# A change to a kernel

A Trainium2 kernel in raw Bass. Each change is traced through the code before it is run; then its result is given, and at the end why.

## The inputs

From the reference program:

~~~python
D_MODEL = 1024
BATCH = 1
SEQ = 256
DEPTH = 1
N_MEM = 256
D_LRU = D_MODEL // 2
LRU_BLOCKS = 8
LRU_BLOCK_DIM = D_LRU // LRU_BLOCKS
CONV_WIDTH = 4
LRU_C = 8.0
D_ATTN = D_MODEL - D_LRU
ATTN_HEADS = 8
ATTN_HEAD_DIM = D_ATTN // ATTN_HEADS
MOBA_BLOCK = 256
MOBA_TOPK = 3
MOBA_Q_CHUNK = 16
D_IN = 2 * D_LRU + 3 * D_ATTN
CROSS_HEADS = 4
CROSS_HEAD_DIM = D_MODEL // CROSS_HEADS
PEER_KEYS = 128
PEER_EXPERTS = PEER_KEYS * PEER_KEYS
PEER_HEADS = 8
PEER_TOPK = 16
PEER_QDIM = 256
PEER_HALF = PEER_QDIM // 2
PEER_TOKEN_CHUNK = 128
PEER_V_SCALE = 0.5
EPS = 1e-6
NEG = -1e30
kernel_name = "hymba_rglru_moba_peer_block"
_drawn_inputs = setup_inputs
def setup_inputs(seed: int = 0) -> dict:
    key = jax.random.key(seed)
    ks = jax.random.split(key, 32)
    def normal(k, shape, scale):
        return jax.random.normal(k, shape, jnp.float32) * scale
    def gain(k, shape):
        return 1.0 + normal(k, shape, 0.02)
    L = DEPTH
    u_a = jax.random.uniform(ks[8], (L, D_LRU), jnp.float32, minval=0.9, maxval=0.999)
    p_a = u_a ** (1.0 / LRU_C)
    lru_lambda = jnp.log(p_a) - jnp.log1p(-p_a)
    return {
        "x": normal(ks[0], (BATCH, SEQ, D_MODEL), 1.0),
        "mem": normal(ks[1], (BATCH, N_MEM, D_MODEL), 1.0),
        "ln_mix_g": gain(ks[2], (L, D_MODEL)),
        "w_in": normal(ks[3], (L, D_MODEL, D_IN), D_MODEL ** -0.5),
        "conv_w": normal(ks[4], (L, CONV_WIDTH, D_LRU), CONV_WIDTH ** -0.5),
        "conv_b": normal(ks[5], (L, D_LRU), 0.01),
        "lru_wa": normal(ks[6], (L, LRU_BLOCKS, LRU_BLOCK_DIM, LRU_BLOCK_DIM), LRU_BLOCK_DIM ** -0.5),
        "lru_ba": normal(ks[7], (L, D_LRU), 0.01),
        "lru_wx": normal(ks[9], (L, LRU_BLOCKS, LRU_BLOCK_DIM, LRU_BLOCK_DIM), LRU_BLOCK_DIM ** -0.5),
        "lru_bx": normal(ks[10], (L, D_LRU), 0.01),
        "lru_lambda": lru_lambda,
        "gn_lru_g": gain(ks[11], (L, D_LRU)),
        "gn_attn_g": gain(ks[12], (L, D_ATTN)),
        "w_out": normal(ks[13], (L, D_MODEL, D_MODEL), D_MODEL ** -0.5),
        "ln_cross_g": gain(ks[14], (L, D_MODEL)),
        "ln_mem_g": gain(ks[15], (L, D_MODEL)),
        "w_cq": normal(ks[16], (L, D_MODEL, D_MODEL), D_MODEL ** -0.5),
        "w_ck": normal(ks[17], (L, D_MODEL, D_MODEL), D_MODEL ** -0.5),
        "w_cv": normal(ks[18], (L, D_MODEL, D_MODEL), D_MODEL ** -0.5),
        "w_co": normal(ks[19], (L, D_MODEL, D_MODEL), D_MODEL ** -0.5),
        "ln_ffn_g": gain(ks[20], (L, D_MODEL)),
        "peer_wq": normal(ks[21], (L, D_MODEL, PEER_HEADS * PEER_QDIM), D_MODEL ** -0.5),
        "peer_subkeys": normal(ks[22], (L, PEER_HEADS, 2, PEER_KEYS, PEER_HALF), PEER_HALF ** -0.5),
        "peer_u": normal(ks[23], (L, PEER_EXPERTS, D_MODEL), D_MODEL ** -0.5),
        "peer_v": normal(ks[24], (L, PEER_EXPERTS, D_MODEL), PEER_V_SCALE),
        "ln_final_g": gain(ks[25], (D_MODEL,)),
    }
def setup_inputs(seed=0):
    import zlib
    import numpy as np
    out = dict(_drawn_inputs(seed))
    spreads = {}
    factors = {'lru_ba': 8.0,
     'lru_bx': 6.934,
     'gn_lru_g': 2.789,
     'ln_cross_g': 7.406,
     'ln_mem_g': 6.05,
     'ln_final_g': 7.841,
     'ln_ffn_g': 8.0}
    for name, (base, spread) in spreads.items():
        noise = np.random.default_rng([zlib.crc32(name.encode()), seed]).standard_normal(out[name].shape)
        drawn = base * np.exp(spread * noise) if base else spread * noise
        out[name] = __import__('jax').numpy.asarray(drawn.astype(out[name].dtype))
    for name, factor in factors.items():
        out[name] = (out[name] * factor).astype(out[name].dtype)
    return out
~~~

## The kernel

This version passes the check below. Parts that the changes do not touch are left out, as marked.

~~~python
from contextlib import ExitStack
import concourse.bass as bass
from concourse import mybir
F32 = mybir.dt.float32
F32R = mybir.dt.float32r
U32 = mybir.dt.uint32
ALU = mybir.AluOpType
ACT = mybir.ActivationFunctionType
X = mybir.AxisListType.X
ds = bass.ds
P = 128
T, D = 256, 1024
TT, DC = T // P, D // P
LC = 4
HEADS, DH = 8, 64
CHEADS, CDH = 4, 256
PH, TOPK, KEYS = 8, 16, 128
CONV = 4
EPS = 1e-6
NEG = -1e30
LOWEST = -3.0e38
WCOL = 256
PAR = {}
# ... lines 24 to 28 left out
NPAR = _at
UNITS = ([("w_in", WCOL * i, "cols") for i in range(8)] + [("w_in", WCOL * i, "rows") for i in range(8, 10)]
# ... lines 31 to 34 left out
U_LRU, U_GATE, U_Q, U_K, U_V, U_CK, U_CV, U_OUT, U_CQ, U_CO, U_PQ = 0, 2, 4, 6, 8, 10, 14, 18, 22, 26, 30
NU = len(UNITS)
WRAW = 4
POOL_LOW = (U_CQ, U_PQ)
DVE_EVAC = set(range(U_OUT, U_CQ)) | set(range(U_CO, U_PQ))
JPB = 8
GRP = 4
def build(nc, x, mem, par, wa, wx, w, keys_t, u_t, v, g_final, out):
    ctx = ExitStack()
    with ctx:
        base = 16512
        def at(name, off, shape, dt=F32):
            return nc.alloc_sbuf_tensor_at(name, [P] + shape, dt, offset=base + off)
        def sem(name):
            return ctx.enter_context(nc.semaphore(name))
        K = 1024
        act_w = at("act_w", 0, [KEYS, T])
        xr = at("xr", 128 * K, [TT, D])
        xt = at("xt", 136 * K, [DC, 2, T], F32R)
        raw = at("raw", 152 * K, [2, 2, D])
        hl = at("hl", 168 * K, [2, 2, D], F32R)
        hl2 = at("hl2", 128 * K, [2, D], F32R)
        hl3v = at("hl3v", 136 * K, [2, D], F32R)
        oh_i1 = at("oh_i1", 136 * K, [2, GRP, P])
        gfin = at("gfin", 146 * K, [D])
        sqd = at("sqd", 140 * K, [3, GRP, P])
        fin = at("fin", 128 * K, [TT, D])
        m = 184 * K
        ident = at("ident", m, [P]); m += 512
        iota = at("iota", m, [P]); m += 512
        pars = at("pars", m, [NPAR]); m += 288
        ones = at("ones", m, [8]); m += 32
        stat = at("stat", m, [112]); m += 448
        kt3 = at("kt3", m, [3, T]); m += 3 * K
        krow = at("krow", m, [3, TT, P]); m += 3 * K
        oh_at = m
        hl3u = at("hl3u", m, [2, D], F32R)
        oh_i0 = at("oh_i0", m, [2, GRP, P])
        oh_j0 = at("oh_j0", m + 4 * K, [2, GRP, P])
        whl = at("whl", m, [4, 2, T], F32R)
        m += 8 * K
        oh_j1 = at("oh_j1", m, [2, GRP, P])
        cand = at("cand", m, [256])
        candw = at("candw", m + K, [256])
        rwork = at("rwork", m + 2 * K, [P])
        eq = at("eq", m + 2 * K + 512, [2, TOPK, TOPK])
        topv = at("topv", m + 4 * K + 512, [3, TOPK])
        topi = at("topi", m + 4 * K + 704, [3, TOPK], U32)
        posu = at("posu", m + 4 * K + 896, [2, TOPK], U32)
        posf = at("posf", m + 4 * K + 1024, [2, TOPK])
        topf = at("topf", m + 4 * K + 1152, [2, TOPK])
        m += 5 * K + 256
        mask = at("mask", m, [3 * P]); m += 1536
        assert base + m <= 229344
        wraw = at("wraw", 0, [WRAW, DC, WCOL])
        wsp = at("wsp", 32 * K, [2, 2, DC, WCOL], F32R)
        mr = at("mr", 64 * K, [TT, D])
        v_sb = at("v_sb", 64 * K, [TT, 512])
        ya = at("ya", 68 * K, [LC, T])
        memt = at("memt", 72 * K, [DC, 2, T], F32R)
        qct = at("qct", 72 * K, [DC, T])
        keys = at("keys", 80 * K, [2 * PH, KEYS])
        xs = at("xs", 88 * K, [TT, D])
        pbuf = at("pbuf", 88 * K, [2, 512])
# ... lines 99 to 104 left out
        vc = at("vc", 120 * K, [TT, D])
        srow = at("srow", 112 * K, [TT * PH, 2, KEYS])
        cx = at("cx", oh_at, [LC, T + CONV - 1])
        lru = at("lru", 152 * K, [8, LC, T])
        cv_, r_, i_, a_, th_, gel = (lru[:, k] for k in range(6))
        qt, ktt = lru[:, 6], lru[:, 7]
        def flat(ap):
            return ap.rearrange("p a b -> p (a b)")
        bank = [ctx.enter_context(nc.psum_tensor(f"bank{i}", [P, 512], F32)) for i in range(4, 8)]
        acc = ctx.enter_context(nc.psum_tensor("acc", [P, 4, 512], F32))
        SS, RS = 0, 16
        ND = 32
        SP = 48
        QS = 96
        WARM = 104
        GS = 72
# ... lines 121 to 123 left out
        s_w0, s_w0h, s_w0l, s_warm, s_yt = (sem(n) for n in ("s_w0_first", "s_w0_first_high", "s_w0_first_low", "s_warm", "s_y_tile0"))
# ... lines 125 to 136 left out
        s_cl = sem("s_cross_low")
        s_ks, s_ke, s_rt, s_ge, s_gr, s_ktr, s_kte = (sem(n) for n in (
            "s_key_scores", "s_key_rows", "s_routed", "s_gate_exp", "s_gates", "s_key_transposed", "s_key_cols"))
        s_raw = [sem(f"s_raw{i}") for i in range(2)]
        s_uh, s_ul, s_um, s_ua = (sem(n) for n in ("s_u_high", "s_u_low", "s_u_mm", "s_u_gelu"))
        s_oi, s_gi, s_dif, s_ojd, s_oja, s_sqd, s_gm, s_gw = (sem(n) for n in (
            "s_onehot_i", "s_gated_i", "s_differences", "s_onehot_j_dve", "s_onehot_j_act", "s_sq_distance", "s_route_mm", "s_route_mul"))
        s_seed = sem("s_seed")
        s_vh, s_vl, s_Wh, s_Wl, s_vm = (sem(n) for n in ("s_v_high", "s_v_low", "s_a_high", "s_a_low", "s_v_mm"))
        s_fs, s_fv, s_fd, s_fin = (sem(n) for n in ("s_fin_squares", "s_fin_var", "s_fin_dev", "s_fin"))
        def pcol(name, c, n=1):
            o = PAR[name][0] + c
            return pars[:, o:o + n]
        def rows(ap):
            return ap.rearrange("(t p) d -> p t d", p=P)
        wd = {n: a.rearrange("(c p) n -> p c n", p=P) for n, a in w.items()}
        vd = v.rearrange("(i q j) d -> q i j d", i=KEYS, j=2)
        SCB, TRB, OUB = 0, 2, 3
        def wsplit(eng, u):
            if u in POOL_LOW:
                eng.wait_ge(s_wlp, POOL_LOW.index(u) + 1)
            else:
                eng.wait_ge(s_wl, u + 1 - sum(1 for k in POOL_LOW if k < u))
        def wevac(eng, u):
            if u in (U_CQ - 1, U_PQ - 1):
                eng.wait_ge(s_res, TT if u < U_CQ else 2 * TT)
            elif u in DVE_EVAC:
                eng.wait_ge(s_wevd, sum(1 for k in DVE_EVAC - {U_CQ - 1} if k <= u))
            else:
                eng.wait_ge(s_weva, sum(1 for k in range(u + 1) if k not in DVE_EVAC))
        def norm_count(n, t):
            return TT * n + t + 1 + (n > 1)
        def eslot(k, part, second):
            return (hl[:, 0], hl[:, 1], hl2, hl3v if second else hl3u)[k][:, part]
        def oh_i(slot):
            return (oh_i0, oh_i1)[slot // 2][:, slot % 2]
        def oh_j(slot):
            return (oh_j0, oh_j1)[slot // 2][:, slot % 2]
        block = ctx.enter_context(nc.Block())
        @block.sync
        def _(sp):
            for t in range(TT):
                sp.dma_start(xr[:, t], x[P * t:P * t + P, :]).then_inc(s_x[t], 16)
            sp.dma_start(pars[:], par).then_inc(s_par, 16)
            sp.dma_start(wraw[:, 0, 0:4], wd["w_in"][:, 0:4, 0:WCOL]).then_inc(s_w0, 16)
            sp.dma_start(wraw[:, 0, 4:8], wd["w_in"][:, 4:8, 0:WCOL]).then_inc(s_wr[0], 16)
            def unit(u):
                name, c0, _ = UNITS[u]
                if u >= WRAW:
                    wsplit(sp, u - WRAW)
                sp.dma_start(wraw[:, u % WRAW], wd[name][:, :, c0:c0 + WCOL]).then_inc(s_wr[u % WRAW], 16)
            unit(1)
            sp.dma_start(mr[:], rows(mem)).then_inc(s_mem, 16)
            for u in range(2, WRAW):
                unit(u)
            sp.wait_ge(s_const, 7)
            for k, src in enumerate((wa, wx)):
                for half in range(2):
                    q = slice(64 * half, 64 * half + 64)
# ... lines 196 to 201 left out
            for q in range(2):
                sp.dma_start(raw[:, q], u_t[q]).then_inc(s_raw[q], 16)
            with sp.Fori(1, KEYS // 4) as it:
                for q in range(2):
                    sp.wait_ge(s_ul, it * 4 - 4 + 2 * q + 2)
                    sp.dma_start(raw[:, q], u_t[ds(it * 2 + q, 1)].rearrange("o p j d -> (o p) j d")).then_inc(s_raw[q], 16)
            for q in range(2):
                sp.wait_ge(s_ul, KEYS - 4 + 2 * q + 2)
                sp.dma_start(raw[:, q], vd[q]).then_inc(s_raw[q], 16)
            sp.wait_ge(s_um, KEYS)
            sp.dma_start(gfin[:], g_final.rearrange("(o d) -> o d", o=1).broadcast_to([P, D])).then_inc(s_gf, 16)
            with sp.Fori(1, KEYS // 4) as it:
                for q in range(2):
                    sp.wait_ge(s_vl, it * 4 - 4 + 2 * q + 2)
                    sp.dma_start(raw[:, q], vd[ds(it * 2 + q, 1)].rearrange("o i j d -> (o i) j d")).then_inc(s_raw[q], 16)
            for t in range(TT):
                for n in range(2):
                    sp.wait_ge(s_fin, 2 * t + n + 1)
                    sp.dma_start(out[P * t:P * t + P, 512 * n:512 * n + 512], fin[:, t, 512 * n:512 * n + 512]).then_inc(s_out, 16)
            sp.wait_ge(s_out, 2 * 16 * TT)
        @block.gpsimd
        def _(pool):
            nc.gpsimd.memset(bd[:].rearrange("p a b c -> p (a b c)"), 0.0).then_inc(s_const, 1)
            nc.gpsimd.memset(ident[:], 0.0).then_inc(s_pool, 1)
            nc.gpsimd.memset(mask[:], 0.0).then_inc(s_pool, 1)
            pool.wait_ge(s_pool, 2)
            nc.gpsimd.affine_select(out=ident[:], in_=ident[:], compare_op=ALU.not_equal, fill=1.0, base=0,
                                    pattern=[[-1, P]], channel_multiplier=1).then_inc(s_const, 1)
            nc.gpsimd.affine_select(out=mask[:, 0:P], in_=mask[:, 0:P], compare_op=ALU.is_ge, fill=NEG, base=0,
                                    pattern=[[-1, P]], channel_multiplier=1).then_inc(s_const, 1)
            nc.gpsimd.affine_select(out=mask[:, P:3 * P], in_=mask[:, P:3 * P], compare_op=ALU.is_ge, fill=NEG, base=P,
                                    pattern=[[-1, 2 * P]], channel_multiplier=1).then_inc(s_const, 1)
            nc.gpsimd.iota(iota[:], pattern=[[1, P]], base=0, channel_multiplier=0,
                           allow_small_or_imprecise_dtypes=True).then_inc(s_const, 1)
            nc.gpsimd.memset(ones[:], 1.0).then_inc(s_const, 1)
            nc.gpsimd.memset(cx[:, :, 0:CONV - 1], 0.0).then_inc(s_const, 1)
            def add(dst, src):
                return nc.gpsimd.tensor_tensor(dst, dst, src, ALU.add)
            pool.wait_ge(s_gss, 1)
            add(r_[:, 0], r_[:, 1]).then_inc(s_gad, 1)
            add(r_[:, 2], r_[:, 3]).then_inc(s_gad, 1)
            pool.wait_ge(s_gad, 2)
            add(r_[:, 0], r_[:, 2]).then_inc(s_gad, 1)
            for c in range(1, LC):
                pool.wait_ge(s_gss, 1 + c + 1)
                pool.wait_ge(s_gad, 2 + c)
                add(i_[:, 0], i_[:, c]).then_inc(s_gad, 1)
            for u in POOL_LOW:
                pool.wait_ge(s_wh, u + 1)
                nc.gpsimd.tensor_tensor(wsp[:, u % 2, 1], wraw[:, u % WRAW], wsp[:, u % 2, 0].bitcast(F32),
                                        ALU.subtract).then_inc(s_wlp, 1)
            pool.wait_ge(s_kte, 3)
            pool.wait_ge(s_um, KEYS)
            def gate_rows(g, t0, slot):
                pool.wait_ge(s_oi, g + 1)
                nc.gpsimd.tensor_tensor(oh_i(slot), oh_i(slot), kt3[:, 2, ds(t0, GRP)].unsqueeze(2).broadcast_to([P, GRP, P]),
                                        ALU.mult).then_inc(s_gi, 1)
            def differences(t0, seen=None):
                if seen is not None:
                    pool.wait_ge(s_oja, seen)
                nc.gpsimd.tensor_tensor(sqd[:, 0], kt3[:, 1, ds(t0, GRP)].unsqueeze(2).broadcast_to([P, GRP, P]),
                                        iota[:].unsqueeze(1).broadcast_to([P, GRP, P]), ALU.subtract).then_inc(s_dif, 1)
            differences(0)
            with pool.Fori(0, T // GRP // 4 - 1) as it:
                for slot in range(4):
                    gate_rows(it * 4 + slot, it * (4 * GRP) + GRP * slot, slot)
                    if slot == 1:
                        differences(it * (4 * GRP) + 4 * GRP, it * 3 + 1)
            for slot in range(4):
                g = T // GRP - 4 + slot
                gate_rows(g, GRP * g, slot)
        @block.scalar
        def _(act):
            chain = [0]
            def link(ins):
                chain[0] += 1
                ins.then_inc(s_act, 1)
                act.wait_ge(s_act, chain[0])
            def w_high(u):
                act.wait_ge(s_wr[u % WRAW], 16 * (u // WRAW + 1))
                if u >= 2:
                    act.wait_ge(s_wmm, u - 1)
                nc.scalar.activation(wsp[:, u % 2, 0], wraw[:, u % WRAW], ACT.Copy).then_inc(s_wh, 1)
            def unit(u):
                if u + 2 < NU:
                    w_high(u + 2)
                if u in DVE_EVAC:
                    return
                act.wait_ge(s_wmm, u + 1)
                dst = unit_dst(u)
                for k in range(2):
                    last = nc.scalar.activation(dst(k), acc[:, 2 * (u % 2) + k, 0:WCOL], ACT.Copy)
                last.then_inc(s_weva, 1)
            def warm_sqrt():
                nc.scalar.activation(stat[:, WARM + 1:WARM + 2], stat[:, WARM:WARM + 1], ACT.Sqrt)
            def tile_deviation(n, t):
                act.wait_ge(s_var, norm_count(n, t))
                nc.scalar.activation(stat[:, RS + 2 * n + t:RS + 2 * n + t + 1], stat[:, SS + 2 * n + t:SS + 2 * n + t + 1],
                                     ACT.Sqrt).then_inc(s_std, 1)
            def squares(n, t, src, junk):
                nc.scalar.activation(junk[:, t], src[:, t], ACT.Square,
                                     accum_out=stat[:, SS + 2 * n + t:SS + 2 * n + t + 1]).then_inc(s_sq, 1)
            def split0(c0, c1):
                return nc.scalar.activation(wsp[:, 0, 0, c0:c1], wraw[:, 0, c0:c1], ACT.Copy)
            def t_high(k, gain, dst):
                for c in range(DC):
                    if c % 2 == 0:
                        act.wait_ge(s_tr, 4 * k + c // 2 + 1)
                    nc.scalar.activation(dst[:, c, 0], bank[c // 2][:, T * (c % 2):T * (c % 2) + T], ACT.Copy,
                                         scale=pcol(gain, c)).then_inc(s_th, 1)
            def unit_dst(u):
                def cols(dst, u0):
                    return lambda k: dst[:, 2 * (u - u0) + k]
                def token_rows(dst, u0):
                    return lambda k: dst[:, k, WCOL * (u - u0):WCOL * (u - u0) + WCOL]
# ... lines 317 to 344 left out
            for mch in range(LC):
                nc.scalar.activation(cv_[:, mch], cx[:, mch, 0:T], ACT.Identity, scale=pcol("conv_w", mch),
                                     bias=pcol("conv_b", mch)).then_inc(s_cv, 1)
            t_high(1, "ln_mem", memt)
            act.wait_ge(s_spe, 1)
            nc.scalar.activation(stat[:, SP + 4:SP + 8], stat[:, SP:SP + 4], ACT.Exp, scale=-1.0).then_inc(s_spc, 1)
            for u in (2, 3):
                unit(u)
            for mch in range(LC):
                act.wait_ge(s_lg, mch + 1)
                nc.scalar.activation(r_[:, mch], bank[mch][:, 0:T], ACT.Sigmoid, bias=pcol("ba", mch))
                nc.scalar.activation(i_[:, mch], bank[mch][:, T:2 * T], ACT.Sigmoid, bias=pcol("bx", mch)).then_inc(s_sg, 1)
            for u in (4, 5):
                unit(u)
# ... lines 359 to 368 left out
            act.wait_ge(s_b2, 1)
            nc.scalar.activation(th_[:], th_[:], ACT.Sqrt, scale=-1.0).then_inc(s_sqr, 1)
            unit(8)
            def group_high(c):
                src, gain = (a_, "gn_lru") if c < LC else (ya, "gn_attn")
                nc.scalar.activation(mixt[:, c, 0], src[:, c % LC], ACT.Copy, scale=pcol(gain, c % LC)).then_inc(s_gh, 1)
            def softmax_exp(n, scale, widths, src):
                slot = n % 2
                st = ND + 6 * slot
                act.wait_ge(s_mx, n + 1)
                o = 0
                for t, wdt in enumerate(widths):
                    last = nc.scalar.activation(pbuf[:, slot, o:o + wdt], src[:, o:o + wdt], ACT.Exp, scale=scale,
                                                bias=stat[:, st + t:st + t + 1], accum_out=stat[:, st + 2 + t:st + 3 + t])
                    o += wdt
                last.then_inc(s_ex, 1)
            def probs_t(n, cols):
                slot = n % 2
                act.wait_ge(s_pt, n + 1)
                if n >= 2:
                    act.wait_ge(s_pv, n - 1)
                nc.scalar.activation(ptr[:, slot, 0:cols], bank[TRB][:, 0:cols], ACT.Copy).then_inc(s_pe, 1)
            for h in range(HEADS):
# ... lines 392 to 394 left out
                if h == 2:
                    act.wait_ge(s_y, 1)
                    nc.scalar.activation(r_[:], a_[:], ACT.Square).then_inc(s_gss, 1)
                    for c in range(LC):
                        group_high(c)
            for c in range(LC, DC):
                act.wait_ge(s_pve, 2 * (c - LC) + 2)
                group_high(c)
                nc.scalar.activation(i_[:, c - LC], ya[:, c - LC], ACT.Square).then_inc(s_gss, 1)
            unit(U_OUT - 1)
            act.wait_ge(s_var, 5)
            nc.scalar.activation(stat[:, RS + 12:RS + 16], stat[:, SS + 12:SS + 16], ACT.Sqrt).then_inc(s_std, 1)
            def residual_units(u0, n):
                def quarter(t, q):
                    c = QS + 4 * t + q
                    return nc.scalar.activation(xs[:, t, WCOL * q:WCOL * q + WCOL], xr[:, t, WCOL * q:WCOL * q + WCOL],
                                                ACT.Square, accum_out=stat[:, c:c + 1])
# ... lines 412 to 421 left out
            def after_norm(u, k, gain):
                act.wait_ge(s_wr[(u + 2) % WRAW], 16 * ((u + 2) // WRAW + 1))
                act.wait_ge(s_wmm, u + 1)
                nc.scalar.activation(wsp[:, u % 2, 0, 0:4], wraw[:, (u + 2) % WRAW, 0:4], ACT.Copy)
                t_high(k, gain, xt)
                nc.scalar.activation(wsp[:, u % 2, 0, 4:8], wraw[:, (u + 2) % WRAW, 4:8], ACT.Copy).then_inc(s_wh, 1)
            residual_units(U_OUT, 2)
            after_norm(U_CQ - 1, 2, "ln_cross")
            def cross_exp(h):
                n = HEADS + h
                softmax_exp(n, CDH ** -0.5, (T, T), bank[SCB + n % 2])
            def cross_out(h):
                act.wait_ge(s_pv, HEADS + h + 1)
                nc.scalar.activation(oct_[:, 2 * h:2 * h + 2, 0], bank[OUB][:].rearrange("p (c t) -> p c t", c=2),
                                     ACT.Copy).then_inc(s_gh, 1)
# ... lines 437 to 457 left out
            for n in range(8):
                act.wait_ge(s_ks, n + 1)
                nc.scalar.activation(sr[:, n // 4, 512 * (n % 4):512 * (n % 4) + 512], bank[n % 4][:], ACT.Copy).then_inc(s_ke, 1)
            def split_high(k, landed, free, ready, second=False):
                if landed is not None:
                    act.wait_ge(s_raw[k // 2], landed)
                if free is not None:
                    act.wait_ge(*free)
                nc.scalar.activation(eslot(k, 0, second), raw[:, k // 2, k % 2], ACT.Copy).then_inc(ready, 1)
            def gelu(j, k):
                act.wait_ge(s_um, j + 1)
                nc.scalar.activation(act_w[:, ds(j, 1)].rearrange("p o t -> p (o t)"), bank[k % 4][:, 0:T], ACT.Gelu).then_inc(s_ua, 1)
            act.wait_ge(s_pv, HEADS + CHEADS)
            for k in range(4):
                split_high(k, 16 if k % 2 == 0 else None, (s_seed, 1) if k == 2 else None, s_uh)
            base16 = 16 * (KEYS // 4)
            with act.Fori(0, KEYS // JPB - 1) as it:
                for jj in range(JPB):
                    j = it * JPB + jj
                    if jj == JPB - 1:
                        act.wait_ge(s_rt, it + 1)
                    gelu(j, jj)
                    split_high(jj % 4, (it * 2 + (jj // 4 + 2)) * 16 if jj % 2 == 0 else None, (s_um, j + 1), s_uh)
            act.wait_ge(s_rt, TT * PH)
            nc.scalar.activation(krow[:, 2], krow[:, 2], ACT.Exp).then_inc(s_ge, 1)
            for jj in range(JPB):
                j = KEYS - JPB + jj
                if jj < 4:
                    split_high(jj, base16 if jj % 2 == 0 else None, (s_um, j + 1), s_uh)
                elif jj < 7:
                    split_high(jj - 4, base16 + 16 if jj % 2 == 0 else None, (s_um, j + 1), s_vh, second=True)
                gelu(j, jj)
                if 4 <= jj < 7:
                    nc.scalar.activation(kt3[:, jj - 4], bank[jj - 4][:, T:2 * T], ACT.Copy).then_inc(s_kte, 1)
            def onehots(it, n, g, t0, slot, first):
                if not first:
                    act.wait_ge(s_gm, g - 3)
                if slot == 0:
                    act.wait_ge(s_dif, it + 1)
                    last = nc.scalar.activation(sqd[:, 0], sqd[:, 0], ACT.Square)
                for k in range(GRP if slot else 0):
                    last = nc.scalar.activation(sqd[:, slot, k], iota[:], ACT.Square, scale=-1.0, bias=kt3[:, 1, ds(t0 + k, 1)])
                last.then_inc(s_sqd, 1)
                act.wait_ge(s_sqd, n + 1)
                nc.scalar.activation(oh_j(slot), sqd[:, slot], ACT.Relu, scale=-1.0, bias=ones[:, 0:1]).then_inc(s_oja, 1)
            act.wait_ge(s_kte, 3)
            for slot in range(3):
                onehots(0, slot, slot, GRP * slot, slot, True)
            with act.Fori(1, T // GRP // 4) as it:
                for slot in range(3):
                    onehots(it, it * 3 + slot, it * 4 + slot, it * (4 * GRP) + GRP * slot, slot, False)
            def a_high(j, slot):
                nc.scalar.activation(whl[:, slot, 0], act_w[:, ds(j, 1)].rearrange("p o t -> p (o t)"), ACT.Copy).then_inc(s_Wh, 1)
            act.wait_ge(s_gw, T // GRP)
            for k in range(4):
                a_high(k, k)
            split_high(3, None, None, s_vh, second=True)
            with act.Fori(0, KEYS // 4 - 1) as it:
                for k in range(4):
                    split_high(k, (it + 2) * 16 + base16 if k % 2 == 0 else None, (s_vm, it * 4 + (k + 1)), s_vh, second=True)
                    a_high(it * 4 + (k + 4), k)
            warm_sqrt()
            for t in range(TT):
                act.wait_ge(*((s_yt, 1) if t == 0 else (s_vm, KEYS)))
                nc.scalar.activation(xs[:, t].rearrange("p (a n) -> p a n", a=2), acc[:, 2 * t:2 * t + 2, :], ACT.Square,
                                     accum_out=stat[:, SS + t:SS + t + 1]).then_inc(s_fs, 1)
                act.wait_ge(s_fv, t + 1)
                nc.scalar.activation(stat[:, RS + t:RS + t + 1], stat[:, SS + t:SS + t + 1], ACT.Sqrt).then_inc(s_fd, 1)
        @block.vector
        def _(dve):
            V = nc.vector
            chain = [0]
            def link(ins):
                chain[0] += 1
                ins.then_inc(s_dve, 1)
                dve.wait_ge(s_dve, chain[0])
            def w_low(u):
                dve.wait_ge(s_wh, u + 1)
                V.tensor_tensor(wsp[:, u % 2, 1], wraw[:, u % WRAW], wsp[:, u % 2, 0].bitcast(F32), ALU.subtract).then_inc(s_wl, 1)
            def unit(u):
                if u + 2 < NU:
                    w_low(u + 2)
            def tile_norm(n, t, src, dst):
                dve.wait_ge(s_sq, TT * n + t + 1 if n < 2 else 2 * TT + 5 * (n - 2) + 3 + t + 1)
                ss = stat[:, SS + 2 * n + t:SS + 2 * n + t + 1]
                if n >= 2:
                    link(V.tensor_reduce(ss, stat[:, QS + 4 * t:QS + 4 * t + 4], X, ALU.add))
                V.tensor_scalar(ss, ss, 1.0 / D, EPS, ALU.mult, ALU.add).then_inc(s_var, 1)
                dve.wait_ge(s_std, norm_count(n, t))
                rd = stat[:, RS + 2 * n + t:RS + 2 * n + t + 1]
                link(V.reciprocal(rd, rd))
                V.tensor_scalar(dst[:, t], src[:, t], rd, None, ALU.mult).then_inc(s_xs, 1)
            def t_low(k, gain, dst):
                for c in range(DC):
                    dve.wait_ge(s_th, DC * k + c + 2 - c % 2)
                    V.scalar_tensor_tensor(dst[:, c, 1], bank[c // 2][:, T * (c % 2):T * (c % 2) + T], pcol(gain, c),
                                           dst[:, c, 0].bitcast(F32), ALU.mult, ALU.subtract).then_inc(s_tl, 1)
# ... lines 555 to 561 left out
            def split0(c0, c1):
                return V.tensor_tensor(wsp[:, 0, 1, c0:c1], wraw[:, 0, c0:c1], wsp[:, 0, 0, c0:c1].bitcast(F32), ALU.subtract)
# ... lines 564 to 620 left out
            def masked_max(h):
                slot = h % 2
                dve.wait_ge(s_sc, h + 1)
                if h >= 2:
                    dve.wait_ge(s_pt, h - 1)
                link(V.scalar_tensor_tensor(pbuf[:, slot, 0:3 * P], bank[SCB + slot][:, 0:3 * P], DH ** -0.5, mask[:],
                                            ALU.mult, ALU.add))
                V.tensor_reduce(stat[:, ND + 6 * slot:ND + 6 * slot + 1], pbuf[:, slot, 0:P], X, ALU.max, negate=True)
                V.tensor_reduce(stat[:, ND + 6 * slot + 1:ND + 6 * slot + 2], pbuf[:, slot, P:3 * P], X, ALU.max,
                                negate=True).then_inc(s_mx, 1)
            def head_out(h):
                half = slice(64 * (h % 2), 64 * (h % 2) + 64)
                dve.wait_ge(s_pv, h + 1)
                V.tensor_copy(ya[half, h // 2], bank[OUB][half, 0:T]).then_inc(s_pve, 1)
            masked_max(0)
            unit(8)
            def group_low(c):
                src, gain = (a_, "gn_lru") if c < LC else (ya, "gn_attn")
                dve.wait_ge(s_gh, c + 1)
                V.scalar_tensor_tensor(mixt[:, c, 1], src[:, c % LC], pcol(gain, c % LC), mixt[:, c, 0].bitcast(F32),
                                       ALU.mult, ALU.subtract).then_inc(s_gl, 1)
# ... lines 642 to 666 left out
            def out_residual(u, t):
                c0 = WCOL * (u - U_OUT)
                xc = xr[:, t, c0:c0 + WCOL]
                for g in range(2):
                    last = V.scalar_tensor_tensor(xc, acc[:, 2 * (u % 2) + t, WCOL * g:WCOL * g + WCOL],
                                                  rs[:, 2 * g + t:2 * g + t + 1], xc, ALU.mult, ALU.add)
                    if g == 0:
                        link(last)
                return last
            def cross_residual(u, t):
                c0 = WCOL * (u - U_CO)
                xc = xr[:, t, c0:c0 + WCOL]
                return V.tensor_tensor(xc, acc[:, 2 * (u % 2) + t, 0:WCOL], xc, ALU.add)
# ... lines 680 to 695 left out
            def cross_max(h):
                n = HEADS + h
                st = ND + 6 * (n % 2)
                dve.wait_ge(s_sc, n + 1)
                link(V.tensor_reduce(stat[:, st:st + 2], bank[SCB + n % 2][:].rearrange("p (t k) -> p t k", t=TT), X, ALU.max))
                dve.wait_ge(s_pt, n - 1)
                V.tensor_scalar(stat[:, st:st + 2], stat[:, st:st + 2], -CDH ** -0.5, None, ALU.mult).then_inc(s_mx, 1)
                normalise(n, (T, T))
            def cross_low(h):
                dve.wait_ge(s_gh, DC + h + 1)
                V.tensor_tensor(oct_[:, 2 * h:2 * h + 2, 1], bank[OUB][:].rearrange("p (c t) -> p c t", c=2),
                                oct_[:, 2 * h:2 * h + 2, 0].bitcast(F32), ALU.subtract).then_inc(s_cl, 1)
# ... lines 708 to 722 left out
            for u in range(U_PQ, NU):
                unit(u)
            def split_low(k, ready, have, second=False):
                dve.wait_ge(*have)
                V.tensor_tensor(eslot(k, 1, second), raw[:, k // 2, k % 2], eslot(k, 0, second).bitcast(F32),
                                ALU.subtract).then_inc(ready, 1)
            ROUTE_LINKS = 20
            chain0 = chain[0]
            def route_pass(it, part):
                n = [5 * part]
                def rlink(ins):
                    n[0] += 1
                    ins.then_inc(s_dve, 1)
                    dve.wait_ge(s_dve, it * ROUTE_LINKS + (chain0 + n[0]))
                def best16(src, work, k):
                    rlink(V.max(topv[:, k, 0:8], src))
                    rlink(V.match_replace(work, topv[:, k, 0:8], src, LOWEST))
                    rlink(V.max(topv[:, k, 8:16], work))
                    V.max_index(topi[:, k, 0:8], topv[:, k, 0:8], src)
                    rlink(V.max_index(topi[:, k, 8:16], topv[:, k, 8:16], work))
# ... lines 743 to 745 left out
                elif part == 2:
                    rlink(V.tensor_tensor(cand[:].rearrange("p (a b) -> p a b", a=TOPK),
                                          topv[:, 0].unsqueeze(2).broadcast_to([P, TOPK, TOPK]),
                                          topv[:, 1].unsqueeze(1).broadcast_to([P, TOPK, TOPK]), ALU.add))
                    best16(cand[:], candw[:], 2)
                else:
                    V.tensor_scalar(posu[:, 0], topi[:, 2], 4, None, ALU.logical_shift_right)
                    rlink(V.tensor_scalar(posu[:, 1], topi[:, 2], 15, None, ALU.bitwise_and))
                    rlink(V.tensor_copy(flat(posf[:]), flat(posu[:])))
                    rlink(V.tensor_tensor(eq[:].rearrange("p a k b -> p (a k) b"),
                                          flat(posf[:]).unsqueeze(2).broadcast_to([P, 2 * TOPK, TOPK]),
                                          iota[:, 0:TOPK].unsqueeze(1).broadcast_to([P, 2 * TOPK, TOPK]), ALU.is_equal))
                    rlink(V.tensor_tensor(eq[:], eq[:], topf[:].unsqueeze(2).broadcast_to([P, 2, TOPK, TOPK]), ALU.mult))
                    kr = krow[:].rearrange("p a t (h k) -> p a (t h) k", k=TOPK)
                    rlink(V.tensor_reduce(kr[:, 0:2, ds(it, 1)].rearrange("p a o k -> p a (o k)"), eq[:], X, ALU.add))
                    V.tensor_scalar(kr[:, 2, ds(it, 1)], topv[:, 2:3], topv[:, 2, 0:1], None, ALU.subtract).then_inc(s_rt, 1)
            for k in range(4):
                split_low(k, s_ul, (s_uh, k + 1))
            dve.wait_ge(s_ke, 8)
            parts = 0
            for j in range(KEYS - 1):
                if j < KEYS - 4:
                    split_low(j % 4, s_ul, (s_uh, j + 5))
                else:
                    split_low(j % 4, s_vl, (s_vh, j + 5 - KEYS), second=True)
                if parts < 4 * TT * PH and 5 * (j + 1) // 8 > parts:
                    route_pass(parts // 4, parts % 4)
                    parts += 1
                if j == KEYS - JPB:
                    dve.wait_ge(s_ge, 1)
                    gk = krow[:, 2].rearrange("p t (h k) -> p (t h) k", k=TOPK)
                    gs = stat[:, GS:GS + TT * PH]
                    chain[0] = chain0 + ROUTE_LINKS * TT * PH
                    link(V.tensor_reduce(gs, gk, X, ALU.add))
                    link(V.reciprocal(gs, gs))
                    V.tensor_tensor(gk, gk, gs.unsqueeze(2).broadcast_to([P, TT * PH, TOPK]), ALU.mult).then_inc(s_gr, 1)
            dve.wait_ge(s_kte, 3)
            dve.wait_ge(s_ua, KEYS)
            def equal(dst, key, t0):
                return V.tensor_tensor(dst, iota[:].unsqueeze(1).broadcast_to([P, GRP, P]),
                                       kt3[:, key, ds(t0, GRP)].unsqueeze(2).broadcast_to([P, GRP, P]), ALU.is_equal)
            def onehots(t0, slot):
                equal(oh_i(slot), 0, t0).then_inc(s_oi, 1)
                if slot == 3:
                    equal(oh_j(slot), 1, t0).then_inc(s_ojd, 1)
            def weigh(g, t0, slot):
                dve.wait_ge(s_gm, g + 1)
                aw = act_w[:, :, ds(t0, GRP)]
                V.tensor_tensor(aw, bank[slot][:].rearrange("p (t j) -> p j t", t=GRP), aw, ALU.mult).then_inc(s_gw, 1)
            for slot in range(4):
                onehots(GRP * slot, slot)
            with dve.Fori(0, T // GRP // 4 - 1) as it:
                for slot in range(4):
                    weigh(it * 4 + slot, it * (4 * GRP) + GRP * slot, slot)
                    onehots(it * (4 * GRP) + GRP * (slot + 4), slot)
            for slot in range(4):
                g = T // GRP - 4 + slot
                weigh(g, GRP * g, slot)
            def a_low(j, slot):
                dve.wait_ge(s_Wh, j + 1)
                V.tensor_tensor(whl[:, slot, 1], act_w[:, ds(j, 1)].rearrange("p o t -> p (o t)"), whl[:, slot, 0].bitcast(F32),
                                ALU.subtract).then_inc(s_Wl, 1)
            for k in range(4):
                a_low(k, k)
            split_low(3, s_vl, (s_vh, 4), second=True)
            with dve.Fori(0, KEYS // 4 - 1) as it:
                for k in range(4):
                    split_low(k, s_vl, (s_vh, it * 4 + (k + 5)), second=True)
                    a_low(it * 4 + (k + 4), k)
            dve.wait_ge(s_gf, 16)
            for t in range(TT):
                dve.wait_ge(s_fs, t + 1)
# ... lines 818 to 820 left out
                for n in range(2):
                    V.scalar_tensor_tensor(fin[:, t, 512 * n:512 * n + 512], acc[:, 2 * t + n, :], stat[:, RS + t:RS + t + 1],
                                           gfin[:, 512 * n:512 * n + 512], ALU.mult, ALU.mult).then_inc(s_fin, 1)
        @block.tensor
        def _(pe):
            def transposes(n, src):
                for t in range(TT):
                    pe.wait_ge(s_xs, TT * n + t + 1)
                    for c in range(DC):
                        o = T * (c % 2) + P * t
                        last = pe.transpose(bank[c // 2][:, o:o + P], src[:, t, P * c:P * c + P], ident[:])
                        if t == 1 and c % 2:
                            last.then_inc(s_tr, 1)
            def unit(u, xin, fresh=None, part=(0, DC)):
# ... lines 835 to 862 left out
            def scores(h):
                half = slice(64 * (h % 2), 64 * (h % 2) + 64)
                b = bank[SCB + h % 2]
                if h >= 2:
                    pe.wait_ge(s_mx, h - 1)
                pe.matmul(b[:, 0:P], qt[half, h // 2, 0:P], ktt[half, h // 2, 0:P], start=True, stop=True)
                pe.matmul(b[:, P:3 * P], qt[half, h // 2, P:2 * P], ktt[half, h // 2, :], start=True, stop=True).then_inc(s_sc, 1)
            def probs_t(h):
                pe.wait_ge(s_pn, h + 1)
                if h >= 1:
                    pe.wait_ge(s_pe, h)
                p = pbuf[:, h % 2]
                pe.transpose(bank[TRB][:, 0:P], p[:, 0:P], ident[:])
                pe.transpose(bank[TRB][:, P:2 * P], p[:, P:2 * P], ident[:])
                pe.transpose(bank[TRB][:, 2 * P:3 * P], p[:, 2 * P:3 * P], ident[:]).then_inc(s_pt, 1)
            def head_pv(h):
                half = slice(64 * (h % 2), 64 * (h % 2) + 64)
                pe.wait_ge(s_pe, h + 1)
                if h >= 1:
                    pe.wait_ge(s_pve, h)
                vh = slice(DH * h, DH * h + DH)
                pe.matmul(bank[OUB][half, 0:T], v_sb[:, 0, vh], ptr[:, h % 2, 0:T], start=True, stop=False)
                pe.matmul(bank[OUB][half, P:T], v_sb[:, 1, vh], ptr[:, h % 2, T:T + P], start=False, stop=True).then_inc(s_pv, 1)
            pe.wait_ge(s_const, 7)
            transposes(0, xs)
# ... lines 888 to 895 left out
            for mch in range(LC):
                pe.matmul(bank[mch][:, 0:T], bd[:, 0, mch], cv_[:, mch], start=True, stop=True)
                pe.matmul(bank[mch][:, T:2 * T], bd[:, 1, mch], cv_[:, mch], start=True, stop=True).then_inc(s_lg, 1)
            for u in range(4, 9):
                unit(u, xt)
# ... lines 901 to 927 left out
            def cross_scores(h):
                n = HEADS + h
                b = bank[SCB + n % 2]
                pe.wait_ge(s_ex, n - 1)
                for t in range(TT):
                    for c in range(2):
                        last = pe.matmul(b[:, T * t:T * t + T], qct[:, 2 * h + c, P * t:P * t + P], kct[:, 2 * h + c, :],
                                         start=(c == 0), stop=(c == 1))
                last.then_inc(s_sc, 1)
            def cross_probs_t(h):
                n = HEADS + h
                pe.wait_ge(s_pn, n + 1)
                pe.wait_ge(s_pe, n)
                for t in range(TT):
                    for k in range(TT):
                        last = pe.transpose(bank[TRB][:, T * k + P * t:T * k + P * t + P], pbuf[:, n % 2, T * t + P * k:T * t + P * k + P],
                                            ident[:])
                last.then_inc(s_pt, 1)
# ... lines 946 to 1002 left out
            last.then_inc(s_seed, 1)
            def u_keys(it, first=False, last_pass=False):
                for k in range(4):
                    pe.wait_ge(s_ul, it * 4 + (k + 1))
                    if first:
                        pe.wait_ge(s_ke, 5 + k)
                    else:
                        pe.wait_ge(s_ua, it * 4 + (k - 3))
                    uh = eslot(k, 0, False).rearrange("p (c i) -> p c i", c=DC)
                    ul = eslot(k, 1, False).rearrange("p (c i) -> p c i", c=DC)
                    for c in range(DC):
                        pe.matmul(bank[k][:, 0:T], uh[:, c], xt[:, c, 0], start=(c == 0), stop=False)
                        pe.matmul(bank[k][:, 0:T], uh[:, c], xt[:, c, 1], start=False, stop=False)
                        last = pe.matmul(bank[k][:, 0:T], ul[:, c], xt[:, c, 0], start=False, stop=(c == DC - 1))
                    if last_pass and k < 3:
                        if k == 0:
                            pe.wait_ge(s_gr, 1)
                        for t in range(TT):
                            last = pe.transpose(bank[k][:, T + P * t:T + P * t + P], krow[:, k, t], ident[:])
                    last.then_inc(s_um, 1)
            u_keys(0, first=True)
            with pe.Fori(1, KEYS // 4 - 1) as it:
                u_keys(it)
            u_keys(KEYS // 4 - 1, last_pass=True)
            pe.wait_ge(s_ua, KEYS)
            pe.wait_ge(s_kte, 3)
            def route(it, slot, first=False):
                pe.wait_ge(s_gi, it * 4 + (slot + 1))
                if slot == 3:
                    pe.wait_ge(s_ojd, it + 1)
                else:
                    pe.wait_ge(s_oja, it * 3 + (slot + 1))
                if not first:
                    pe.wait_ge(s_gw, it * 4 + (slot - 3))
                for k in range(GRP):
                    last = pe.matmul(bank[slot][:, P * k:P * k + P], oh_i(slot)[:, k], oh_j(slot)[:, k], start=True, stop=True)
                last.then_inc(s_gm, 1)
            for slot in range(4):
                route(0, slot, first=True)
            with pe.Fori(1, T // GRP // 4) as it:
                for slot in range(4):
                    route(it, slot)
            def v_key(j, slot, last_key=False):
                pe.wait_ge(s_vl, j + 1)
                pe.wait_ge(s_Wl, j + 1)
                vh, vl = eslot(slot, 0, True), eslot(slot, 1, True)
                for t in range(TT):
                    ah, al = whl[:, slot, 0, P * t:P * t + P], whl[:, slot, 1, P * t:P * t + P]
                    for k, (a, b) in enumerate(((ah, vh), (ah, vl), (al, vh))):
                        for n in range(2):
                            last = pe.matmul(acc[:, 2 * t + n], a, b[:, 512 * n:512 * n + 512], start=False,
                                             stop=last_key and k == 2, skip_group_check=True)
                    if last_key and t == 0:
                        last.then_inc(s_yt, 1)
                last.then_inc(s_vm, 1)
            with pe.Fori(0, KEYS // 4 - 1) as it:
                for slot in range(4):
                    v_key(it * 4 + slot, slot)
            for slot in range(4):
                v_key(KEYS - 4 + slot, slot, last_key=slot == 3)
def kernel(**inputs):
    import numpy as np
    import concourse.bacc as bacc
    from concourse.bass_utils import run_bass_kernel_spmd as run
    def chunks(a, n):
        return np.asarray(a).reshape(-1, n, P).transpose(2, 0, 1).reshape(P, -1)
    i = {k: np.asarray(a) for k, a in inputs.items()}
    par = np.concatenate([
        chunks(i["ln_mix_g"][0], DC), chunks(i["ln_mem_g"][0], DC), chunks(i["ln_cross_g"][0], DC), chunks(i["ln_ffn_g"][0], DC),
        chunks(i["gn_lru_g"][0], LC), chunks(i["gn_attn_g"][0], LC), chunks(i["conv_w"][0], LC), chunks(i["conv_b"][0], LC),
        chunks(i["lru_ba"][0], LC), chunks(i["lru_bx"][0], LC), chunks(i["lru_lambda"][0], LC)], axis=1)
    u_t = i["peer_u"][0].reshape(KEYS, KEYS // 2, 2, DC, P).transpose(1, 4, 2, 3, 0).reshape(KEYS // 2, P, 2, D)
    keys_t = i["peer_subkeys"][0].reshape(2 * PH, KEYS, P).transpose(2, 0, 1)
    arrays = {
        "x": i["x"][0], "mem": i["mem"][0], "par": par, "wa": i["lru_wa"][0], "wx": i["lru_wx"][0],
        "w_in": i["w_in"][0], "w_ck": i["w_ck"][0], "w_cv": i["w_cv"][0], "w_out": i["w_out"][0], "w_cq": i["w_cq"][0],
        "w_co": i["w_co"][0], "w_pq": i["peer_wq"][0], "keys_t": keys_t, "u_t": u_t, "v": i["peer_v"][0],
        "g_final": i["ln_final_g"],
    }
    arrays = {k: np.ascontiguousarray(a) for k, a in arrays.items()}
    nc = bacc.Bacc("TRN2", target_bir_lowering=False, num_devices=1)
    ap = {k: nc.dram_tensor(k, a.shape, mybir.dt.from_np(a.dtype), kind="ExternalInput").ap() for k, a in arrays.items()}
    out = nc.dram_tensor("out", (T, D), F32, kind="ExternalOutput").ap()
    w = {k: ap[k] for k in ("w_in", "w_ck", "w_cv", "w_out", "w_cq", "w_co", "w_pq")}
    build(nc, ap["x"], ap["mem"], ap["par"], ap["wa"], ap["wx"], w, ap["keys_t"], ap["u_t"], ap["v"], ap["g_final"], out)
    r = run(nc, [arrays], core_ids=[0])
    return r.results[0]["out"].reshape(1, T, D)
~~~

## The check

Each version is built for the chip and then run in the instruction-level simulator with its race detector on. The run must end, and the outputs must be finite and agree with the reference within bounds. A version can fail by a data race, a semaphore race, a deadlock, NaN or inf, wrong values, a read of memory that it has not written, or a refusal by the build. The simulator fills memory that was never written with NaN and refuses most reads of bytes that still belong to an earlier tile.

## Change 1, to the kernel above

~~~diff
--- before.py
+++ after.py
@@ -57,7 +57,7 @@
         hl3v = at("hl3v", 136 * K, [2, D], F32R)
         oh_i1 = at("oh_i1", 136 * K, [2, GRP, P])
         gfin = at("gfin", 146 * K, [D])
-        sqd = at("sqd", 140 * K, [3, GRP, P])
+        sqd12 = at("sqd12", 140 * K, [2, GRP, P])
         fin = at("fin", 128 * K, [TT, D])
         m = 184 * K
         ident = at("ident", m, [P]); m += 512
@@ -66,14 +66,15 @@
         ones = at("ones", m, [8]); m += 32
         stat = at("stat", m, [112]); m += 448
         kt3 = at("kt3", m, [3, T]); m += 3 * K
+        sqd0 = at("sqd0", m, [GRP, P])
         krow = at("krow", m, [3, TT, P]); m += 3 * K
         oh_at = m
         hl3u = at("hl3u", m, [2, D], F32R)
-        oh_i0 = at("oh_i0", m, [2, GRP, P])
+        oh_j1 = at("oh_j1", m, [2, GRP, P])
         oh_j0 = at("oh_j0", m + 4 * K, [2, GRP, P])
         whl = at("whl", m, [4, 2, T], F32R)
         m += 8 * K
-        oh_j1 = at("oh_j1", m, [2, GRP, P])
+        oh_i0 = at("oh_i0", m, [2, GRP, P])
         cand = at("cand", m, [256])
         candw = at("candw", m + K, [256])
         rwork = at("rwork", m + 2 * K, [P])
@@ -168,6 +169,8 @@
             return TT * n + t + 1 + (n > 1)
         def eslot(k, part, second):
             return (hl[:, 0], hl[:, 1], hl2, hl3v if second else hl3u)[k][:, part]
+        def sqd(slot):
+            return sqd12[:, slot - 1] if slot else sqd0[:]
         def oh_i(slot):
             return (oh_i0, oh_i1)[slot // 2][:, slot % 2]
         def oh_j(slot):
@@ -251,7 +254,6 @@
                 nc.gpsimd.tensor_tensor(wsp[:, u % 2, 1], wraw[:, u % WRAW], wsp[:, u % 2, 0].bitcast(F32),
                                         ALU.subtract).then_inc(s_wlp, 1)
             pool.wait_ge(s_kte, 3)
-            pool.wait_ge(s_um, KEYS)
             def gate_rows(g, t0, slot):
                 pool.wait_ge(s_oi, g + 1)
                 nc.gpsimd.tensor_tensor(oh_i(slot), oh_i(slot), kt3[:, 2, ds(t0, GRP)].unsqueeze(2).broadcast_to([P, GRP, P]),
@@ -259,7 +261,7 @@
             def differences(t0, seen=None):
                 if seen is not None:
                     pool.wait_ge(s_oja, seen)
-                nc.gpsimd.tensor_tensor(sqd[:, 0], kt3[:, 1, ds(t0, GRP)].unsqueeze(2).broadcast_to([P, GRP, P]),
+                nc.gpsimd.tensor_tensor(sqd0[:], kt3[:, 1, ds(t0, GRP)].unsqueeze(2).broadcast_to([P, GRP, P]),
                                         iota[:].unsqueeze(1).broadcast_to([P, GRP, P]), ALU.subtract).then_inc(s_dif, 1)
             differences(0)
             with pool.Fori(0, T // GRP // 4 - 1) as it:
@@ -494,12 +496,12 @@
                     act.wait_ge(s_gm, g - 3)
                 if slot == 0:
                     act.wait_ge(s_dif, it + 1)
-                    last = nc.scalar.activation(sqd[:, 0], sqd[:, 0], ACT.Square)
+                    last = nc.scalar.activation(sqd0[:], sqd0[:], ACT.Square)
                 for k in range(GRP if slot else 0):
-                    last = nc.scalar.activation(sqd[:, slot, k], iota[:], ACT.Square, scale=-1.0, bias=kt3[:, 1, ds(t0 + k, 1)])
+                    last = nc.scalar.activation(sqd(slot)[:, k], iota[:], ACT.Square, scale=-1.0, bias=kt3[:, 1, ds(t0 + k, 1)])
                 last.then_inc(s_sqd, 1)
                 act.wait_ge(s_sqd, n + 1)
-                nc.scalar.activation(oh_j(slot), sqd[:, slot], ACT.Relu, scale=-1.0, bias=ones[:, 0:1]).then_inc(s_oja, 1)
+                nc.scalar.activation(oh_j(slot), sqd(slot), ACT.Relu, scale=-1.0, bias=ones[:, 0:1]).then_inc(s_oja, 1)
             act.wait_ge(s_kte, 3)
             for slot in range(3):
                 onehots(0, slot, slot, GRP * slot, slot, True)
@@ -779,8 +781,7 @@
                     link(V.tensor_reduce(gs, gk, X, ALU.add))
                     link(V.reciprocal(gs, gs))
                     V.tensor_tensor(gk, gk, gs.unsqueeze(2).broadcast_to([P, TT * PH, TOPK]), ALU.mult).then_inc(s_gr, 1)
-            dve.wait_ge(s_kte, 3)
-            dve.wait_ge(s_ua, KEYS)
+            dve.wait_ge(s_kte, 1)
             def equal(dst, key, t0):
                 return V.tensor_tensor(dst, iota[:].unsqueeze(1).broadcast_to([P, GRP, P]),
                                        kt3[:, key, ds(t0, GRP)].unsqueeze(2).broadcast_to([P, GRP, P]), ALU.is_equal)
@@ -793,6 +794,9 @@
                 aw = act_w[:, :, ds(t0, GRP)]
                 V.tensor_tensor(aw, bank[slot][:].rearrange("p (t j) -> p j t", t=GRP), aw, ALU.mult).then_inc(s_gw, 1)
             for slot in range(4):
+                if slot == 2:
+                    dve.wait_ge(s_kte, 3)
+                    dve.wait_ge(s_um, KEYS)
                 onehots(GRP * slot, slot)
             with dve.Fori(0, T // GRP // 4 - 1) as it:
                 for slot in range(4):
@@ -1042,24 +1046,28 @@
             with pe.Fori(1, T // GRP // 4) as it:
                 for slot in range(4):
                     route(it, slot)
-            def v_key(j, slot, last_key=False):
+            def v_wait(j):
                 pe.wait_ge(s_vl, j + 1)
                 pe.wait_ge(s_Wl, j + 1)
+            def v_tile(slot, t, last_key=False):
                 vh, vl = eslot(slot, 0, True), eslot(slot, 1, True)
-                for t in range(TT):
-                    ah, al = whl[:, slot, 0, P * t:P * t + P], whl[:, slot, 1, P * t:P * t + P]
-                    for k, (a, b) in enumerate(((ah, vh), (ah, vl), (al, vh))):
-                        for n in range(2):
-                            last = pe.matmul(acc[:, 2 * t + n], a, b[:, 512 * n:512 * n + 512], start=False,
-                                             stop=last_key and k == 2, skip_group_check=True)
-                    if last_key and t == 0:
-                        last.then_inc(s_yt, 1)
-                last.then_inc(s_vm, 1)
+                ah, al = whl[:, slot, 0, P * t:P * t + P], whl[:, slot, 1, P * t:P * t + P]
+                for k, (a, b) in enumerate(((ah, vh), (ah, vl), (al, vh))):
+                    for n in range(2):
+                        last = pe.matmul(acc[:, 2 * t + n], a, b[:, 512 * n:512 * n + 512], start=False,
+                                         stop=last_key and k == 2, skip_group_check=True)
+                return last
             with pe.Fori(0, KEYS // 4 - 1) as it:
                 for slot in range(4):
-                    v_key(it * 4 + slot, slot)
+                    v_wait(it * 4 + slot)
+                    v_tile(slot, 0)
+                    v_tile(slot, 1).then_inc(s_vm, 1)
             for slot in range(4):
-                v_key(KEYS - 4 + slot, slot, last_key=slot == 3)
+                v_wait(KEYS - 4 + slot)
+                last = v_tile(slot, 0, slot == 3)
+            last.then_inc(s_yt, 1)
+            for slot in range(4):
+                v_tile(slot, 1, slot == 3).then_inc(s_vm, 1)
 def kernel(**inputs):
     import numpy as np
     import concourse.bacc as bacc
~~~

### Trace

**1. The hunks in order.**
- `sqd` at 140 K (6 KiB) becomes `sqd12` (4 KiB, 140–144 K). `sqd0` (2048 bytes) goes at the start of `krow`.
- `oh_j1` takes the place of `oh_i0` at `oh_at`. `oh_i0` moves onto `cand`/`candw`/`rwork`/`eq`.
- A helper `sqd(slot)` is added.
- Pool loses `wait_ge(s_um, KEYS)`, and its `differences` writes `sqd0`.
- ACT `onehots` uses `sqd0` and `sqd(slot)`.
- DVE replaces `s_kte >= 3` and `s_ua >= KEYS` by `s_kte >= 1`. At slot 2 it adds `s_kte >= 3` and `s_um >= KEYS`.
- PE splits `v_key` into `v_wait` and `v_tile`. The last four keys run tile 0 for all slots, then `s_yt`, then tile 1 for all slots with `s_vm`.

**2. Shapes and extents.**
`sqd0` is 4·128·4 = 2048 bytes, which is `krow[:, 0]` and `krow[:, 1]` (1024 each). `krow[:, 2]` is outside it. `oh_i0` is 4096 bytes from m. `eq` runs from 2560 to 4608 and `topv` starts at 4608, so the `topv`, `topi`, `posu`, `posf` and `topf` bytes are untouched. `m` advances as before, so total space is unchanged. `sqd12[:, slot - 1]` is [P, GRP, P], and `[:, k]` on it gives [P, P], matching `iota[:]`. For slot 0 the `range` is empty. The operands are all SBUF, legal for ACT and Pool.

**3. Can Pool write `sqd0` while PE still reads `krow`?**
Pool waits `s_kte >= 3`. The third increment follows the copy at jj=6, itself behind `gelu(126, 6)`, which waits `s_um >= 127`. In the last pass the `s_um` increments for k=0,1,2 sit on the last transposes of `krow[:, k, t]`. Count 127 therefore covers all six transposes, as the tensor-engine page says matmuls complete in program order. The DVE writers of `krow` precede `s_gr`, which PE awaited. The `sqd0` bytes are free at `s_kte = 3`.

**4. Does the lost `s_um` wait on Pool expose `xt`?**
Pool now writes only `sqd0` and `oh_i(slot)`. Slots 0 and 1 are in `oh_i0`, outside `xt` (136–152 K). Slots 2 and 3 are in `oh_i1` at 136 K, behind `s_oi >= 3`, which DVE raises only after its own `s_um >= KEYS`. The order carries through that chain.

**5. The DVE slots 0 and 1.**
`equal(oh_i(slot), 0, t0)` reads `kt3[:, 0]`, written by the first `s_kte` increment. The destination covers routing scratch used only by DVE, in `route_pass` (partly left out). The last pass runs near j=102, its printed uses of `cand` and `eq` are followed by `rlink` waits, and twenty-odd `split_low` instructions with waits come after. The write to `oh_i0` at j > 126 is behind them.

Slot 3 adds `oh_j(3)`, reading `kt3[:, 1]` and writing `oh_at` + 2 K over `hl3u`, after `s_kte >= 3` and `s_um >= 128`. The last reader of `hl3u` is key 127, so it is done.

**6. Is `act_w` still protected without `s_ua` on DVE?**
`weigh` waits `s_gm >= g + 1`. PE raises `s_gm` in `route`, behind `pe.wait_ge(s_ua, KEYS)`. All 128 gelu writes are therefore complete before the first `aw` update. The banks are ordered by the same wait.

**7. ACT one-hots and `whl`.**
ACT passed `s_um >= 128` in `gelu(127, 7)` before its first `onehots`, so writes to `sqd12` over `xt` and to `oh_j0`/`oh_j1` over `hl3u` follow PE's reads. For it=3, slot 0 waits `s_gm >= 9`, so the round 2 use of that slot is finished. Pool's rewrite of `sqd0` still waits `s_oja >= it * 3 + 1`, the Relu that read it. `whl` covers both `oh_j` pairs, and ACT writes it after `s_gw >= 64`, which follows all 64 `s_gm` increments.

**8. Counts in the v loop.**
The PE `Fori` runs it=0..30, giving `s_vm` = 124. ACT's largest wait inside its loop is 30·4+4 = 124. PE's last `v_wait` needs `s_vl` = 128 (3 + 1 + 124) and `s_Wl` = 128 (4 + 124). Neither depends on the final four `s_vm` increments, so there is no cycle. Accumulation into `acc` stays with `start=False`, and each tile keeps its own two banks.

**9. What does `s_yt` now certify?**
PE order at the end is tile 0 of slots 0,1,2,3, then `s_yt`, then tile 1 of slots 0,1,2,3. Before the change, at `s_yt` only tile 1 of slot 3 was outstanding, reading `hl3v` at 136–144 K. Now tile 1 of slots 0 to 3 is outstanding. Those read `hl` (168–184 K), `hl2` (128–136 K) and `hl3v`, plus all of `whl`. Which writes does `s_yt` release?

**10. ACT after `s_yt`.**
It squares `acc` banks 0 and 1 into `xs[:, 0]` at 88–92 K, inside `act_w`. PE's wait on `s_Wl >= 128` came before `s_yt`, so both splits have finished reading `act_w`. PE is then writing `acc` banks 2 and 3, so no bank is shared. These accesses are ordered or disjoint.

**11. DVE after `s_fs`.**
For t=0 DVE waits `s_fs >= 1` and then writes `fin[:, 0, 0:512]` and `fin[:, 0, 512:1024]`. `fin = at("fin", 128 * K, [TT, D])` puts tile 0 at 128–132 K. `hl2 = at("hl2", 128 * K, [2, D], F32R)` puts slot 2's high part on exactly those bytes. PE's `v_tile(2, 1)` reads `vh = eslot(2, 0, True)`, which is `hl2[:, 0]`, four times after `s_yt`.

Does a line order the two? ACT takes `s_yt` for t=0 and `(s_vm, KEYS)` only for t=1. `s_fs` 1 and `s_fd` 1 descend from `s_yt` alone, and `s_gf` concerns `gfin`. Three DVE lines there (818–820) are left out; they have to raise `s_fv`, which ACT awaits. The printed lines show no wait on `s_vm` above 124 before the t=0 write.

**12. Do the two meet in time?**
After `s_yt`, PE runs six 512-column matmuls for slot 0, six for slot 1, then six for slot 2. At about 0.21 µs each at best, slot 2 reads from about 2.6 to 3.9 µs. ACT needs roughly 1 µs for the 1024-element square plus a short Sqrt, and DVE some small operations and a 512-element product. The writes land in the same few microseconds, and order is absent whatever the speeds.

**13. Weighing.**
The relocations of `sqd0`, `oh_i0` and `oh_j1` and the thinned waits close by the semaphore chains above. The reordered tail does not. The early `s_yt` lets DVE write `fin[:, 0]` over `hl2[:, 0]` while PE may still read it for key 126, tile 1. Wrong values would be a later consequence, and the race detector should report the unordered pair first. The forecast is a data race.

Verdict before the run: it fails with a data race (chance of passing: 4 in 100).

### Result

The version read memory that it had not written, or went out of bounds.

~~~text
RuntimeError: Attempt to read data for sbuf tensor hl2_54 (id: 11) accessed memory that's potentially conflicting with
  - fin_59 (line 47, 
~~~

## Trying a fix

Step 11 found it: the message's `hl2` is read by `v_tile(2, 1)` after `s_yt` has released `fin[:, 0]` onto the same 128 K bytes. The message is cut after line 47. `fin` needs bytes dead at `s_yt`; moving it preserves the early release.

~~~diff
--- before.py
+++ after.py
@@ -59,5 +59,5 @@
         gfin = at("gfin", 146 * K, [D])
         sqd12 = at("sqd12", 140 * K, [2, GRP, P])
-        fin = at("fin", 128 * K, [TT, D])
+        fin = at("fin", 152 * K, [TT, D])
         m = 184 * K
         ident = at("ident", m, [P]); m += 512
~~~

`fin` now covers 152–160 K, the first half of `raw`. Before `s_yt`, PE waits `s_vl >= 128`, so every split has read `raw`, and each split followed its landed DMA. The pending tile 1 reads use `hl`, `hl2`, `hl3v` and `whl`, all elsewhere; `gfin` ends at 150 K. No count or space total changes. The remaining risk is a race in the relocated routing buffers that the earlier stop hid, or one in a left-out line. Chance of passing: 90 in 100.

The patched version passed the check.

The run bears out the cause: with `fin` at 152 K the check passes, and no second fault shows. The patch cures the overlap, adds no wait, and gives up neither the early `s_yt` nor any other line of the change. It proves no relocated buffer or thinned wait separately, since no run tested those hunks alone; the patched version was not run on a chip.

## Why change 1 failed

A write that a signal releases may fall only on bytes whose last read that signal covers, unless something else, such as another wait or an explicit drain, orders the write after the read. Here the simulator met the late read of `hl2` after `fin` had been written over its bytes, and refused it. That no wait in the left-out DVE lines 818–820 holds the write back follows from the message, not from a printed line.

Before the change, slot 2's tile 1 was issued ahead of `s_yt`, so issue order protected these bytes. By the code, a chip has no ordering there in the failing version either: the matmul could multiply by normalised output instead of `v` rows, spoiling tile 1 (not run).

The trace in hindsight. The cause was found; the class was wrong. Step 11 names the exact pair. Step 13 then said "the race detector should report the unordered pair first" without testing which check meets it first. The check's text says the simulator refuses most reads of bytes that still belong to an earlier tile, and the message shows that it guards two named tensors sharing an address in the same way.

Step 12 stopped at "The writes land in the same few microseconds". Its own figures went further: about 1 µs for the square, a short Sqrt, small DVE operations, and slot 2's read only after about 2.6 µs. A write beginning first was likely, which makes the later PE read the offending access. Those PE figures borrow a rate measured for bf16, and the operands here are F32R, so they are only an estimate.

Step 9 overstates one read: tile 1 takes only columns 128 to 255 of each part of `whl`, not "all of `whl`". Nothing turns on it. Step 11 decides the case and holds.

To carry over. When a completion signal is moved ahead of reads that used to precede it, list every buffer those later reads touch. Compare their bytes with what the signal's waiters write, and with what the engines that those waiters release write (here DVE, through ACT's `s_fs`), up to the next wait that covers the reads. If the overlap is between differently named tensors and the write comes first, this simulator may refuse the read before any race is reported.
